# A change to a kernel

A Trainium2 kernel in Tile. Each change is traced through the code before it is run; then its result is given, and at the end why.

## The inputs

From the reference program:

~~~python
D_MODEL = 1024
BATCH = 1
SEQ = 512
DEPTH = 1
DEC_BATCH = 8
DEC_SEQ = 4
PAST_LEN = 4096
PAGE_SIZE = 128
BR_WIDTH = D_MODEL
N_BRANCH = 4
SSD_HEAD_DIM = 64
SSD_HEADS = BR_WIDTH // SSD_HEAD_DIM
SSD_GROUPS = 2
SSD_STATE = 128
SSD_CONV = 4
SSD_CONV_DIM = BR_WIDTH + 2 * SSD_GROUPS * SSD_STATE
S5_GROUP = 16
S5_GROUPS = BR_WIDTH // S5_GROUP
S5_STATE = 64
ML_HEADS = 4
ML_HEAD_DIM = BR_WIDTH // ML_HEADS
MEM_TOKENS = 256
XA_HEADS = 4
XA_HEAD_DIM = BR_WIDTH // XA_HEADS
CHUNK = 64
EPS = 1e-6
IN_SIZES = (BR_WIDTH, SSD_CONV_DIM, SSD_HEADS, BR_WIDTH, BR_WIDTH, BR_WIDTH, BR_WIDTH, BR_WIDTH,
            ML_HEADS, ML_HEADS, BR_WIDTH, BR_WIDTH, BR_WIDTH, BR_WIDTH, N_BRANCH * D_MODEL)
D_IN = sum(IN_SIZES)
kernel_name = 'hybrid_ssd_s5_mlstm_memxattn_step'
_first_inputs = setup_inputs
_narrow_inputs = setup_inputs
~~~

The reference program's inputs, by name, type and shape:

~~~text
x_prompt: float32 [1, 512, 1024]
x_sample: float32 [8, 4, 1024]
mem_prompt: float32 [1, 256, 1024]
cache_mem_k: float32 [1, 8, 256, 4, 256]
cache_mem_v: float32 [1, 8, 256, 4, 256]
state_ssd_conv: float32 [1, 8, 3, 1536]
state_ssd: float32 [1, 8, 16, 64, 128]
state_s5_re: float32 [1, 8, 64, 64]
state_s5_im: float32 [1, 8, 64, 64]
state_mlstm_c: float32 [1, 8, 4, 256, 256]
state_mlstm_n: float32 [1, 8, 4, 256]
state_mlstm_m: float32 [1, 8, 4]
norm_in: float32 [1, 1024]
w_in: float32 [1, 1024, 15896]
b_gate: float32 [1, 4096]
b_igate: float32 [1, 4]
b_fgate: float32 [1, 4]
ssd_conv_w: float32 [1, 4, 1536]
ssd_conv_b: float32 [1, 1536]
ssd_dt_bias: float32 [1, 16]
ssd_a_log: float32 [1, 16]
ssd_d: float32 [1, 16]
ssd_norm: float32 [1, 1024]
s5_a_re: float32 [1, 64, 64]
s5_a_im: float32 [1, 64, 64]
s5_log_dt: float32 [1, 64]
s5_b_re: float32 [1, 64, 64, 16]
s5_b_im: float32 [1, 64, 64, 16]
s5_c_re: float32 [1, 64, 16, 64]
s5_c_im: float32 [1, 64, 16, 64]
s5_d: float32 [1, 1024]
s5_glu_w: float32 [1, 1024, 1024]
s5_glu_b: float32 [1, 1024]
ml_norm: float32 [1, 4, 256]
mem_norm: float32 [1, 1024]
w_mem_kv: float32 [1, 1024, 2048]
w_down: float32 [1, 4, 1024, 1024]
w_out: float32 [1, 1024, 1024]
final_norm: float32 [1024]
~~~

## The kernel

This version passes the check below. Parts that the changes do not touch are left out, as marked.

~~~python
from contextlib import ExitStack
import concourse.bass as bass
import concourse.tile as tile
from concourse import mybir
from concourse.masks import make_identity
from concourse._compat import with_exitstack
F32 = mybir.dt.float32
F32R = mybir.dt.float32r
AF = mybir.ActivationFunctionType
ALU = mybir.AluOpType
AX = mybir.AxisListType
PSUM = bass.MemoryType.PSUM
MUL, ADD, SUB, MAX, MIN = ALU.mult, ALU.add, ALU.subtract, ALU.max, ALU.min
P = 128
D = 1024
TP = 512
NB = 8
TS = 32
NT = TP + TS
HALF = NT // 2
NK = D // P
EPS = 1e-6
NEG = -1.0e30
GSQ = (0.7978845608028654 * 0.044715) ** 0.5
C_Z_SSD, C_XBC, C_DT, C_U, C_Z_S5 = 0, 1024, 2560, 2576, 3600
C_Q, C_K, C_V, C_I, C_F, C_O, C_Z_ML = 4624, 5648, 6672, 7696, 7700, 7704, 8728
C_QX, C_ZX, C_G = 9752, 10776, 11800
@with_exitstack
def hybrid_kernel(ctx: ExitStack, tc: tile.TileContext, I, O):
    nc = tc.nc
    V, G, S, T = nc.vector, nc.gpsimd, nc.scalar, nc.tensor
    dma = nc.sync.dma_start
    cst = ctx.enter_context(tc.tile_pool(name="cst", bufs=1))
    wp = ctx.enter_context(tc.tile_pool(name="wp", bufs=2))
    psg = ctx.enter_context(tc.tile_pool(name="psg", bufs=2, space=PSUM))
    pst = ctx.enter_context(tc.tile_pool(name="pst", bufs=4, space=PSUM))
    def ctile(shape, name, dt=F32):
        return cst.tile(shape, dt, name=name, tag=name)
    def bank(name="bk"):
        return pst.tile([P, 512], F32, name=name, tag="bk")
    def bc(ap, axis, n):
        ap = ap.unsqueeze(axis)
        shape = list(ap.shape)
        shape[axis] = n
        return ap.to_broadcast(shape)
    def copy(eng, out, in_):
        if eng is S:
            S.copy(out, in_)
        else:
            eng.tensor_copy(out, in_)
    def tt(eng, out, a, b, op):
        eng.tensor_tensor(out, a, b, op)
    def stt(out, a, s, b, op0, op1):
        V.scalar_tensor_tensor(out, a, s, b, op0, op1)
    def cmul(e1, e2, outr, outi, ar, ai, br, bi, t1, t2):
        tt(e1, outr, ar, br, MUL)
        tt(e2, t1, ai, bi, MUL)
        tt(e1, outr, outr, t1, SUB)
        tt(e2, outi, ar, bi, MUL)
        tt(e1, t2, ai, br, MUL)
        tt(e2, outi, outi, t2, ADD)
    st0 = ctx.enter_context(ExitStack())
    x0 = st0.enter_context(tc.tile_pool(name="x0", bufs=2, side="right", reuse_waits="tile"))
    def load(w):
        raw = wp.tile([P, NK, P], F32, name="raw", tag="raw", bufs=3)
        dma(raw, w.rearrange("(k p) c -> p k c", p=P))
        return raw
    def wcols(c0):
        return I["w_in"][0][:, c0:c0 + P]
    xn, qraw = [], []
    QL = (2, 3, 4)
    nrow = x0.tile([P, D], F32, name="nrow", tag="nrow", bufs=1)
    for c in range(5):
        xt = x0.tile([P if c < 4 else TS, D], F32, name="xt", tag=f"xt{c}", bufs=1)
# ... lines 75 to 90 left out
    def exp_pow(out, x):
        p = x.shape[0]
        e = ecol[0:p, :]
        while len(e.shape) < len(x.shape):
            e = e.unsqueeze(1)
        tt(G, out, e.to_broadcast(list(x.shape)), x, ALU.pow)
    def rsqrt_col(out, ss, scale):
        p, n = ss.shape
        G.tensor_scalar(out, ss, scale, EPS, MUL, ADD)
        tt(G, out, out, nhalf[0:p, :].to_broadcast([p, n]), ALU.pow)
    mneg = ctile([P, P], "mneg")
    G.memset(mneg, 0.0)
    G.affine_select(out=mneg, in_=mneg, pattern=[[1, P]], compare_op=ALU.is_ge, fill=NEG, base=0, channel_multiplier=-1)
    mnegs = ctile([TS, NB, 4], "mnegs")
    G.affine_select(out=mnegs, in_=mneg[0:TS, 0:TS].rearrange("p (b t) -> p b t", t=4), pattern=[[-4, NB], [0, 4]],
                    compare_op=ALU.is_ge, fill=NEG, base=0, channel_multiplier=1)
# ... lines 107 to 109 left out
    G.affine_select(out=bmask, in_=bmask, pattern=[[-4, NB], [1, TS]], compare_op=ALU.is_ge, fill=0.0, base=0,
                    channel_multiplier=0)
    G.affine_select(out=bmask, in_=bmask, pattern=[[4, NB], [-1, TS]], compare_op=ALU.is_ge, fill=0.0, base=3,
                    channel_multiplier=0)
    brow = ctile([96, NB], "brow")
    G.memset(brow, 1.0)
    G.affine_select(out=brow[0:TS], in_=brow[0:TS], pattern=[[-4, NB]], compare_op=ALU.is_ge, fill=0.0, base=0,
                    channel_multiplier=1)
    G.affine_select(out=brow[0:TS], in_=brow[0:TS], pattern=[[4, NB]], compare_op=ALU.is_ge, fill=0.0, base=3,
                    channel_multiplier=-1)
# ... lines 120 to 122 left out
    e2f = x0.tile([112, 16], F32, name="e2f", tag="e2f", bufs=1)
# ... lines 124 to 128 left out
    oh = ctile([P, NK, NT], "oh", F32R)
    ol = ctile([P, NK, NT], "ol", F32R)
    kst = [cst.tile([P, 2, NT], F32R, name=f"kst{q}", tag=f"st{q}") for q in range(4)]
    merged = ctile([P, NK, NT], "merged")
    x2, o2 = (xh, xl), (oh, ol)
    ev = ctx.enter_context(tc.tile_pool(name="ev", bufs=2))
    def halves(t):
        return t.rearrange("p (a t) -> p a t", a=2)
    def unit(w, op, perm=False, raw=None, cols=HALF, nh=2, apart=False, later=False, cuts=None):
        if raw is None:
            raw = load(w)
        hi = wp.tile([P, NK, P], F32R, name="whi", tag="whi")
        lo = wp.tile([P, NK, P], F32R, name="wlo", tag="wlo")
        rv, hv, lv = raw, hi, lo
        if perm:
            rv = raw.rearrange("p k (g c) -> p k g c", c=16)
            hv = hi.rearrange("p k (c g) -> p k g c", g=8)
            lv = lo.rearrange("p k (c g) -> p k g c", g=8)
        S.copy(hv, rv)
        tt(V, lv, rv, hv.bitcast(F32), SUB)
        ps = psg.tile([P, 2, 512], F32, name="pu", tag="pu")
        xhi, xlo = op
        def part(rng):
            for k in range(NK):
                for wt, xt, first in ((hi, xhi, k == 0), (hi, xlo, False), (lo, xhi, False)):
                    last = k == NK - 1 and wt is lo
                    for a in rng:
                        c0, c1 = cuts[a] if cuts else (a * cols, (a + 1) * cols)
                        T.matmul(ps[:, a, 0:c1 - c0], wt[:, k, :], xt[:, k, c0:c1], start=first, stop=last)
        if later:
            return ps, part
        for rng in ([(a,) for a in range(nh)] if apart else (range(nh),)):
            part(rng)
        return ps
    def zgate(pool, c0, tag="zz", bufs=None):
        pu = unit(wcols(c0), x2)
        z = pool.tile([P, NT], F32, name="zz", tag=tag, bufs=bufs)
        S.activation(halves(z), pu[:, :, 0:HALF], AF.Tanh, scale=0.5)
        stt(halves(z), halves(z), 1.0, pu[:, :, 0:HALF], ADD, MUL)
        return z
    def put(hv, lv, v, scale):
        S.activation(hv, v, AF.Copy, scale=scale)
        stt(lv, v, scale, hv.bitcast(F32), MUL, SUB)
    def take(src, scale):
        for i in range(NK):
            put(oh[:, i, :], ol[:, i, :], src[i], scale)
    def gate_down(k, first=False):
        gq = []
        for i in range(NK + 2):
            if i < NK:
                pg = unit(wcols(C_G + k * D + i * P), x2)
                g = ev.tile([P, NT], F32, name="gt", tag="gt")
                S.activation(halves(g), pg[:, :, 0:HALF], AF.Tanh, scale=0.5, bias=colh("b_gate", k * NK + i))
                gq.append(g)
                yield
            if i < 1:
                continue
            if i > NK:
                return
            g = gq[i - 1]
            pd = unit(I["w_down"][0, k][:, (i - 1) * P:i * P], o2)
            if first:
                stt(halves(merged[:, i - 1, :]), halves(g), 1.0, pd[:, :, 0:HALF], ADD, MUL)
            else:
                stt(halves(g), halves(g), 1.0, pd[:, :, 0:HALF], ADD, MUL)
                tt(G, merged[:, i - 1, :], merged[:, i - 1, :], g, ADD)
            yield i
    def step(gen, n=1):
        for _ in range(n):
            next(gen, None)
    early = []
    EC, NE, ECUT = 1, 2, ((0, 256), (256, NT))
    for c in range(5):
        n = P if c < 4 else TS
        sq = x0.tile([P, D], F32, name="sq", tag="sq")
        ss = x0.tile([P, 1], F32, name="ss", tag="ss")
        S.activation(sq[0:n], xn[c], AF.Square, accum_out=ss[0:n])
        r = x0.tile([P, 1], F32, name="r", tag="r")
# ... lines 207 to 230 left out
    xp0 = xp0c.enter_context(tc.tile_pool(name="xp0", bufs=1, side="left", reuse_waits="tile"))
    rowA = xp0.tile([116, P], F32, name="rowA", tag="rowA")
# ... lines 233 to 250 left out
    rowB = xp0.tile([40, P], F32, name="rowB", tag="rowB")
# ... lines 252 to 260 left out
    def col(nm, i):
        o = offs[nm] + i
        return colA[:, o:o + 1]
    def colh(nm, i):
        o = offs[nm] + i
        return colH[:, o:o + 1]
    xp0c.close()
    xac = ExitStack()
    xa = xac.enter_context(tc.tile_pool(name="xa", bufs=1, side="right", reuse_waits="tile"))
    krow = [kst[i // 2][:, i % 2, 0:512].rearrange("p (r m) -> p r m", r=2) for i in range(NK)]
    vh, vl = (xa.tile([P, 2, D], F32R, name=n, tag=n) for n in ("vh", "vl"))
    qs = xa.tile([P, 8, TS], F32, name="qxs", tag="qxs")
    zs = xa.tile([P, 8, TS], F32, name="zxs", tag="zxs")
# ... lines 274 to 287 left out
    xm = xmc.enter_context(tc.tile_pool(name="xm", bufs=1, side="right", reuse_waits="tile"))
    mh = xm.tile([P, NK, 256], F32R, name="mh", tag="mh")
    mlo = xm.tile([P, NK, 256], F32R, name="mlo", tag="mlo")
    xm0c = ExitStack()
    xm0 = xm0c.enter_context(tc.tile_pool(name="xm0", bufs=1, side="right", reuse_waits="tile"))
    for c in range(2):
        xt = xm0.tile([P, D], F32, name="mt", tag="mt", bufs=2)
        dma(xt, I["mem_prompt"][0, c * P:(c + 1) * P, :])
        sc = xm0.tile([P, 2], F32, name="msc", tag="msc")
        sq = xm0.tile([P, D], F32, name="msq", tag="msq")
        S.activation(sq, xt, AF.Square, accum_out=sc[:, 0:1])
# ... lines 299 to 301 left out
        for hb in range(2):
# ... lines 303 to 307 left out
            f = xm0.tile([P, 4, P], F32, name="mf", tag="mf")
# ... lines 309 to 313 left out
        pu = unit(wcols(C_QX + i * P), x2)
# ... lines 315 to 317 left out
    def mem_units():
        for i in range(16):
            pu = unit(I["w_mem_kv"][0][:, i * P:(i + 1) * P], (mh, mlo), cols=256, nh=1)
            src = xm.tile([P, 256], F32, name="vfm", tag="vfm", bufs=2)
# ... lines 322 to 329 left out
            mo = xm.tile([P, 2, P], F32, name="mo", tag="mo", bufs=2)
# ... lines 331 to 338 left out
    mflat = merged.rearrange("p k t -> p (k t)")
    moff = [0]
    def mtemp(n):
        moff[0] += n
        assert moff[0] <= NK * NT
        return mflat[:, moff[0] - n:moff[0]]
# ... lines 345 to 364 left out
    xk = xmc.enter_context(tc.tile_pool(name="xk", bufs=2, side="right", reuse_waits="tile"))
    pacc = pst.tile([P, 512], F32, name="pacc3", tag="bk")
    for b in range(NB):
        step(mu, 2)
        qm = xk.tile([P, 8, TS], F32, name="qmx", tag="qmx")
        tt(G, qm, qs, bc(bmask[:, b, :], 1, 8), MUL)
        kb = xk.tile([P, 2, D], F32, name="kb", tag="kb")
# ... lines 372 to 374 left out
        for h in range(4):
            kt_ = xk.tile([P, 2, 256], F32, name="kbt", tag="kbt")
# ... lines 377 to 386 left out
    xv = xac.enter_context(tc.tile_pool(name="xv", bufs=2, side="right", reuse_waits="tile"))
    xp = xac.enter_context(tc.tile_pool(name="xh", bufs=1, side="right", reuse_waits="tile"))
    sc = xv.tile([P, 2], F32, name="xss", tag="xss")
    V.tensor_reduce(sc[:, 0:1], pacc[:, 0:256], AX.X, MAX)
    V.tensor_scalar(sc[:, 0:1], sc[:, 0:1], -1.0 / 16.0, None, MUL)
    ps_ = xv.tile([P, 256], F32, name="pss", tag="pss", bufs=1)
# ... lines 393 to 398 left out
    pts = xv.tile([P, 2, P], F32, name="pts", tag="pts", bufs=1)
    V.tensor_copy(pts.rearrange("p m t -> p (m t)"), pb[:, 0:256])
    def heads_():
        for h in range(4):
            qrow = slice(2 * h, 2 * h + 2)
            qx = (oh[:, qrow], ol[:, qrow])
            pr_ = xp.tile([P, 4, 256], F32, name="prb", tag="prb", bufs=2)
            sc = xp.tile([P, 8], F32, name="xsc", tag="xsc", bufs=2)
# ... lines 407 to 423 left out
            ph, pl = (xp.tile([P, 2, TP], F32R, name=n, tag=n) for n in ("ph", "pl"))
# ... lines 425 to 430 left out
            for dt in range(2):
                pb = bank("ppv")
                es = slice(h * 256 + dt * P, h * 256 + (dt + 1) * P)
                for m in range(2):
                    for j, (v_, p_) in enumerate(((vh, ph), (vh, pl), (vl, ph))):
                        T.matmul(pb, v_[:, m, es], p_[:, m, :], start=m == 0 and j == 0, stop=m == 1 and j == 2)
                zz = zgate(xp, C_ZX + h * 256 + dt * P)
                yield
                V.tensor_copy(zs[:, 2 * h + dt, :], zz[:, TP:NT])
                y = zz[:, 0:TP]
                tt(V, y, y, pb, MUL)
                put(oh[:, 2 * h + dt, 0:TP], ol[:, 2 * h + dt, 0:TP], y, 0.5)
    s5c = ExitStack()
    s5 = s5c.enter_context(tc.tile_pool(name="s5", bufs=1, side="left", reuse_waits="tile"))
    NV = 80
    def pt_(shape, name, dt=F32):
        return s5.tile(shape, dt, name=name, tag=name)
# ... lines 448 to 462 left out
    def s5_setup():
# ... lines 464 to 474 left out
        are, aim, adr, adi = (ac[:, i, :] for i in range(4))
# ... lines 476 to 478 left out
        MAGIC = 12582912.0
# ... lines 480 to 560 left out
        yield
        pd = bank("pd")
        T.transpose(pd[0:16, 0:64], sdg, ident[0:64, 0:64])
        V.tensor_copy(d16, pd[0:16, 0:64])
    hd = heads_()
    pacc = pst.tile([P, 512], F32, name="pacc4", tag="bk")
    def s5_rot(q):
        er, ei = ev_[q][:, 0], ev_[q][:, 1]
        G.memset(er[:, :, :, 0:1], 1.0)
        G.memset(ei[:, :, :, 0:1], 0.0)
        for m in range(6):
            n = 1 << m
            t1, t2 = (mflat[:, (2 * q + i) * 256:(2 * q + i) * 256 + 8 * n].rearrange("p (f a k) -> p f a k", f=2, a=4) for i in range(2))
            wm = tuple(bc(pw8[:, ri, m, 8 * q:8 * q + 8].rearrange("p (f a) -> p f a", a=4), 3, n) for ri in range(2))
            cmul(G, G, er[:, :, :, n:2 * n], ei[:, :, :, n:2 * n], er[:, :, :, 0:n], ei[:, :, :, 0:n], *wm, t1, t2)
    su = s5_setup()
    for b in range(NB):
        step(hd)
        step(su, 2)
        pm = xv.tile([P, 8, TS], F32, name="pmx", tag="qmx")
        tt(G, pm, pts.rearrange("p m (h t) -> p (m h) t", h=4), bc(bmask[:, b, :], 1, 8), MUL)
        for m in range(2):
            vb = xv.tile([P, D], F32, name="vb", tag="vb")
            dma(vb, I["cache_mem_v"][0, b, m * P:(m + 1) * P].rearrange("p h d -> p (h d)"))
            for h in range(4):
                T.matmul(pacc[32 * h:32 * h + 32, 0:256], pm[:, 4 * m + h, :], vb[:, h * 256:(h + 1) * 256],
                         start=b == 0 and m == 0, stop=b == 7 and m == 1, tile_position=(0, 32 * h))
    step(hd, 16)
    step(su, 4)
    stp = [cst.tile([P, 2, NT], F32, name=f"st{q}", tag=f"st{q}") for q in range(4)]
    stag = [stp[i // 2][:, i % 2] for i in range(NK)]
    ev_ = [t[:, :, 0:512].rearrange("p f (r a k) -> p r f a k", r=2, a=4) for t in stp]
    for q in range(4):
        s5_rot(q)
    os2 = xv.tile([P, 256], F32, name="os2", tag="pss", bufs=1)
    V.tensor_copy(os2, pacc[:, 0:256])
# ... lines 597 to 599 left out
    yv = xv.tile([P, 8, TS], F32, name="yvx", tag="yvx", bufs=1)
    for dt in range(2):
        tt(V, yv.rearrange("p (h a) t -> p a h t", a=2)[:, dt], pb[:, dt * P:(dt + 1) * P].rearrange("p (h t) -> p h t", h=4),
           zs.rearrange("p (h a) t -> p a h t", a=2)[:, dt], MUL)
    put(oh[:, :, TP:NT], ol[:, :, TP:NT], yv, 0.5)
    xac.close()
    gd = gate_down(3, first=True)
    s5d = s5c.enter_context(tc.tile_pool(name="s5d", bufs=2, space=bass.MemoryType.DRAM))
    s5r = s5c.enter_context(tc.tile_pool(name="s5r", bufs=1, side="right", reuse_waits="tile"))
    kds = [s5d.tile([16, 8, 240], F32, name=f"kd{i}", tag=f"kd{i}", bufs=1) for i in range(2)]
    kz = s5r.tile([16, 8, P], F32, name="kz", tag="kt")
# ... lines 611 to 613 left out
    def s5_in(f):
        pu = unit(wcols(C_U + f * P), x2, perm=True)
        uf = s5r.tile([P, 8, NV], F32, name="uf", tag="uf", bufs=1)
        G.memset(uf[:, 4:8, 0:8], 0.0)
        G.memset(uf[:, 0:4, 72:80], 0.0)
        S.copy(uf[:, :, 8:42], pu[:, 0, 0:272].rearrange("p (k s) -> p s k", s=8))
        S.copy(uf[:, :, 42:72], pu[:, 1, 0:240].rearrange("p (k s) -> p s k", s=8))
        us = pu[:, 1, 240:272].rearrange("p (b t) -> p t b", t=4)
        V.tensor_copy(uf[:, 0:4, 0:8], us)
        V.tensor_copy(uf[:, 4:8, 72:80], us)
        U = s5r.tile([P, 8, NV], F32, name="U", tag="U", bufs=2)
        ud = s5d.tile([8, P, NV], F32, name="ud", tag="ud")
        dma(ud.rearrange("q p k -> p q k")[:, ::-1], uf)
        dma(U, ud.rearrange("q (c g) k -> (q c) g k", g=8))
        return U
    def s5_mats(f):
        gs = slice(4 * f, 4 * f + 4)
        def e4(a, m):
            return bc(a[:, 0:m, gs].rearrange("p l a -> p a l"), 3, 16)
        bm = s5r.tile([P, 2, 4, 8, 16], F32, name="bm", tag="bm")
        q1 = s5r.tile([P, 4, 9, 16], F32, name="q1", tag="sc1")
        q2 = s5r.tile([P, 4, 9, 16], F32, name="q2", tag="sc2")
        bbrf, bbif = bc(bbr[:, gs, :], 2, 8), bc(bbi[:, gs, :], 2, 8)
        cmul(V, G, bm[:, 0], bm[:, 1], e4(pwr, 8), e4(pwi, 8), bbrf, bbif, q1[:, :, 0:8, :], q2[:, :, 0:8, :])
        bt = s5r.tile([P, 2, 4, P], F32, name="bt", tag="bt")
        for ri in range(2):
            pb = bank("pbt")
            for a in range(4):
                T.transpose(pb[:, a * P:(a + 1) * P], bm[:, ri, a].rearrange("p l c -> p (l c)"), ident)
            copy(S if ri else V, bt[:, ri].rearrange("p a n -> p (a n)"), pb)
        cm = s5r.tile([P, 8, 9, 16], F32, name="cm", tag="cm", bufs=2)
        cmv = cm.rearrange("p (a b) l c -> p a b l c", b=2)
        ctrf, ctif = bc(ctr[:, gs, :], 2, 9), bc(cti[:, gs, :], 2, 9)
        q1 = s5r.tile([P, 4, 9, 16], F32, name="q1", tag="sc1")
        q2 = s5r.tile([P, 4, 9, 16], F32, name="q2", tag="sc2")
        tt(G, q1, e4(pwr, 9), ctrf, MUL)
        tt(V, q2, e4(pwi, 9), ctif, MUL)
        for g2 in range(2):
            pr = slice(64 * g2, 64 * g2 + 64)
            tt(V, cmv[0:64, :, g2], q1[pr], q2[pr], SUB)
        q1 = s5r.tile([P, 4, 9, 16], F32, name="q1", tag="sc1")
        q2 = s5r.tile([P, 4, 9, 16], F32, name="q2", tag="sc2")
        tt(G, q1, e4(pwi, 9), ctrf, MUL)
        tt(G, q2, e4(pwr, 9), ctif, MUL)
        for g2 in range(2):
            pr = slice(64 * g2, 64 * g2 + 64)
            stt(cmv[64:128, :, g2], q1[pr], -1.0, q2[pr], MUL, SUB)
        bbs = s5r.tile([P, 4, 2, 16], F32, name="bbs", tag="bbs")
        for ri, src in enumerate((bbr, bbi)):
            for g2 in range(2):
                V.tensor_copy(bbs[64 * ri:64 * ri + 64, :, g2, :], src[64 * g2:64 * g2 + 64, gs])
        pk = bank("pk")
        for g2 in range(2):
            for a in range(4):
                T.matmul(pk[32 * a:32 * a + 16, g2 * P:(g2 + 1) * P], bbs[:, a, g2, :],
                         cm[:, 2 * a + g2, 0:8, :].rearrange("p l c -> p (l c)"), start=True, stop=True,
                         tile_position=(0, 32 * a))
        kt = s5r.tile([16, 8, P], F32, name="kt", tag="kt")
        for a in range(4):
            copy(S if a % 2 else V, kt[:, 2 * a:2 * a + 2, :].rearrange("p g x -> p (g x)"), pk[32 * a:32 * a + 16, 0:256])
        dk = s5r.tile([16, 8, 16], F32, name="dk", tag="bbs")
        tt(G, dk, bc(ident[0:16, 0:16], 1, 8), bc(d16[:, 8 * f:8 * f + 8], 2, 16), MUL)
        tt(G, kt[:, :, 0:16], kt[:, :, 0:16], dk, ADD)
        kd = kds[f % 2]
        dma(kd[:, :, 112:240], kt)
        tp = s5r.tile([P, 8, P], F32, name="tp", tag="tp", bufs=2)
        dma(tp, bass.AP(tensor=kd.tensor, offset=kd.offset, ap=[[16, 8], [8 * 240, 16], [240, 8], [1, P]]))
        return bt, cm, tp, ev_[f // 2][:, :, f % 2]
    def s5_scan(f, U, bt, E):
# ... lines 683 to 691 left out
        gr = s5r.tile([P, 4, 64], F32, name="gr", tag="gr")
        gi = s5r.tile([P, 4, 64], F32, name="gi", tag="gi")
        t1 = s5r.tile([P, 4, 64], F32, name="t1", tag="t1")
        t2 = s5r.tile([P, 4, 64], F32, name="t2", tag="t2")
# ... lines 696 to 705 left out
        hs_ = s5r.tile([P, 8, 73], F32, name="hs", tag="hs")
        hsv = hs_.rearrange("p (a b) k -> p a b k", b=2)
        G.memset(hs_[:, :, 8:9], 0.0)
        t1 = s5r.tile([P, 4, 64], F32, name="t1", tag="t1")
        t2 = s5r.tile([P, 4, 64], F32, name="t2", tag="t2")
        t3 = s5r.tile([P, 4, 64], F32, name="t3", tag="t3")
        t4 = s5r.tile([P, 4, 64], F32, name="t4", tag="t4")
# ... lines 713 to 724 left out
        t1 = s5r.tile([P, NB, 4], F32, name="s1", tag="t1")
        t2 = s5r.tile([P, NB, 4], F32, name="s2", tag="t2")
# ... lines 727 to 731 left out
    def s5_y(f, U, cm, tp, hs_):
        yj = s5r.tile([P, 8, 72], F32, name="yj", tag="uf")
        for hb in range(2):
            py = bank("py")
            for g4 in range(4):
                g = 4 * hb + g4
                o = py[:, g4 * 72:(g4 + 1) * 72]
                T.matmul(o, tp[:, g, :], U[:, g, 0:72], start=True, stop=False)
                T.matmul(o, cm[:, g, 1:9, :].rearrange("p l c -> p (l c)"), hs_[:, g, 0:72], start=False, stop=True)
            S.copy(yj[:, 4 * hb:4 * hb + 4, :].rearrange("p g k -> p (g k)"), py[:, 0:288])
        yt = s5r.tile([P, 8, 72], F32, name="yt", tag="yt")
        yd = s5d.tile([P, 8, 72], F32, name="yd", tag="yd")
        dma(yd, yj)
        dma(yt, yd.rearrange("(j c) g k -> (c g) j k", c=16))
        return yt
    def s5_out(f, yt):
        pn = [bank("pn0"), bank("pn1")]
        T.matmul(pn[0][:, 0:272], permid, yt[:, :, 8:42].rearrange("p j k -> p k j"), start=True, stop=True)
        T.matmul(pn[1][:, 0:240], permid, yt[:, :, 42:72].rearrange("p j k -> p k j"), start=True, stop=True)
        T.matmul(pn[1][:, 240:272], permid, yt[:, 0:4, 0:8].rearrange("p j b -> p b j"), start=True, stop=True)
        for a in range(2):
            y = pn[a][:, 0:HALF]
            ga = stag[f][:, a * HALF:(a + 1) * HALF]
            S.activation(ga, y, AF.Square, scale=GSQ)
            stt(ga, ga, 0.7978845608028654, y, ADD, MUL)
            S.activation(ga, ga, AF.Tanh)
            stt(ga, ga, 1.0, y, ADD, MUL)
    us_, mt_, yt = [s5_in(0)], s5_mats(0), None
    step(gd)
    us_.append(s5_in(1))
    step(gd)
    for f in range(8):
        bt, cm, tp, E = mt_
# ... lines 765 to 769 left out
        yt = s5_y(f, us_[f], cm, tp, hs_)
        if f < 6:
            us_.append(s5_in(f + 2))
        step(gd, (1, 2, 2, 2, 2, 1, 2, 2)[f])
    s5_out(7, yt)
    ph = bank("pho")
    T.transpose(ph[0:64, 0:P], hp, ident)
    ho = [s5r.tile([P, 4, P], F32, name="ho", tag=t) for t in ("sc1", "sc2")]
# ... lines 778 to 785 left out
    s5c.close()
    step(gd, 16)
    mid = ctx.enter_context(tc.tile_pool(name="mid", bufs=1, side="right", reuse_waits="tile"))
    def mtile(shape, name, dt=F32):
        return mid.tile(shape, dt, name=name, tag=name)
    AM = mtile([48, NT], "AM", F32R)
# ... lines 792 to 795 left out
    def glu(gl):
# ... lines 797 to 800 left out
        for i in range(NK):
            pg = unit(I["s5_glu_w"][0][:, i * P:(i + 1) * P], o2)
            sg = gl.tile([P, NT], F32, name="sg", tag="sg")
# ... lines 804 to 810 left out
    with tc.tile_pool(name="sd", bufs=1, side="right", reuse_waits="tile") as sd:
        def dtile(shape, name, dt=F32):
            return sd.tile(shape, dt, name=name, tag=name)
        def head_pair(pool, j):
            hp2 = pool.tile([112, 2, 64], F32R, name="hp2", tag="hp2")
            V.tensor_copy(hp2, bc(e2[:, 2 * j:2 * j + 2], 2, 64))
            return hp2.rearrange("p h q -> p (h q)")
        glp = tc.tile_pool(name="glp", bufs=1, side="left", reuse_waits="tile")
# ... lines 819 to 821 left out
        raw = wp.tile([P, NK, P], F32, name="raw", tag="raw", bufs=3)
# ... lines 823 to 825 left out
        pu = unit(None, x2, raw=raw)
# ... lines 827 to 835 left out
        BC = dtile([P, 4, NT], "BC")
# ... lines 837 to 841 left out
        AH = dtile([112, NT], "AH", F32R)
        dec = dtile([P, 128], "dec")
        sdpc = ExitStack()
        sdp = sdpc.enter_context(tc.tile_pool(name="sdp", bufs=1, side="right", reuse_waits="tile"))
        TM = sdp.tile([P, 4, P], F32, name="TM", tag="TM")
        btok = sdp.tile([P, 4, 2, P], F32, name="btok", tag="btok")
        cbT = sdp.tile([P, 2, TP], F32, name="cbT", tag="cbT")
        decP = dec[:, 0:64].rearrange("p (c h) -> p c h", c=4)
        decS = dec[:, 64:128].rearrange("p (j b) -> p j b", j=8)
        def rows():
            with tc.tile_pool(name="sx", bufs=1, side="left", reuse_waits="tile") as sx:
                smask = sx.tile([16, NT], F32, name="smask", tag="smask")
# ... lines 854 to 856 left out
                X = sx.tile([96, NT], F32, name="spX", tag="spX")
                e = sx.tile([96, NT], F32, name="spe", tag="spe")
                z = sx.tile([96, NT], F32, name="spz", tag="spz")
                q = sx.tile([96, NT], F32, name="spq", tag="spq")
                sp = sx.tile([96, NT], F32, name="sp", tag="sp")
                V.tensor_scalar(halves(X), pu[0:96, :, 0:HALF], bcol[:, 0:1], bcol[:, 1:2], ADD, MUL)
                irow = sx.tile([4, NT], F32, name="irow", tag="irow")
# ... lines 864 to 880 left out
                lfrow = sx.tile([4, NT], F32, name="lfrow", tag="lfrow")
                V.tensor_scalar(lfrow, sp[64:68, :], -1.0, None, MUL)
                RS = sx.tile([P, NT], F32, name="RS", tag="RS")
# ... lines 884 to 888 left out
                la = sx.tile([16, NT], F32, name="la", tag="spX")
                V.tensor_scalar(la, sp[0:16], nega, -1.0, MUL, MUL)
                acs = sx.tile([16, NT], F32, name="acs", tag="acs")
# ... lines 892 to 895 left out
                tl = sx.tile([16, NT], F32, name="tl", tag="spe")
# ... lines 897 to 903 left out
                eacs = sx.tile([16, NT], F32, name="eacs", tag="spz")
                S.activation(eacs, acs, AF.Exp)
                for o, src in ((0, acs), (64, eacs)):
                    S.copy(AH[o:o + 16], src)
                    hs = sx.tile([16, NT], F32, name="hs", tag="spq")
# ... lines 909 to 911 left out
                dd = sx.tile([16, 4, 16], F32, name="dd", tag="dd")
# ... lines 913 to 928 left out
                d0 = sx.tile([4, NT], F32, name="d0", tag="spX")
                d1 = sx.tile([4, NT], F32, name="d1", tag="spe")
                V.tensor_copy(d0, lfrow)
                V.tensor_copy(d1, irow)
                m0 = sx.tile([4, 12], F32, name="m0", tag="m0")
                mt = sx.tile([4, NB], F32, name="mt", tag="mt")
# ... lines 935 to 939 left out
                mrow = sx.tile([4, NT], F32, name="mrow", tag="spz")
                V.tensor_tensor_scan(mrow, d0, d1, 0.0, ADD, MAX)
                yield
                brw = sx.tile([4, NT], F32, name="brw", tag="spq")
# ... lines 944 to 947 left out
                MR = sx.tile([P, NT], F32, name="MR", tag="RS")
                G.memset(MR, 0.0)
                yield
                bs = sx.tile([4, NT], F32, name="bs", tag="sp")
                tt(V, bs, irow, brw, SUB)
                V.tensor_copy(MR[0:4], bs)
                am = sx.tile([4, NT], F32, name="am", tag="spX")
# ... lines 955 to 957 left out
                wi_ = sx.tile([4, NT], F32, name="wi_", tag="irow")
                we = sx.tile([4, NT], F32, name="we", tag="lfrow")
# ... lines 960 to 973 left out
                dm = sx.tile([4, 12, 4], F32, name="dm", tag="dd")
# ... lines 975 to 996 left out
        srp = tc.tile_pool(name="sdr", bufs=2, side="right", reuse_waits="tile")
        sr = srp.__enter__()
        for q in range(3):
            cvr = sr.tile([24, 512], F32, name="cvr", tag="M", bufs=1)
# ... lines 1001 to 1005 left out
        CW = 572
        def conv(ct):
            pu = unit(wcols(C_XBC + ct * P), x2)
            R = sr.tile([P, CW], F32, name="cR", tag="cR")
# ... lines 1010 to 1016 left out
            y = sr.tile([P, CW], F32, name="cY", tag="cY", bufs=1)
# ... lines 1018 to 1024 left out
        def samp(t):
            return t[:, 515:571].rearrange("p (b s) -> p b s", s=7)[:, :, 0:4]
# ... lines 1027 to 1044 left out
        gd = gate_down(1)
        for j in range(8):
            g = j // 4
            R, y = conv(j)
            x = sr.tile([P, TP], F32, name="xj", tag="xj", bufs=1)
# ... lines 1050 to 1056 left out
            xd = sr.tile([P, 4, 2, 64], F32, name="xd", tag="xd", bufs=1)
            xe = sr.tile([P, 4, 2, 64], F32, name="xe", tag="xe", bufs=1)
# ... lines 1059 to 1061 left out
            M = sr.tile([P, 2, TP], F32, name="M", tag="M", bufs=1)
# ... lines 1063 to 1076 left out
            Y = sr.tile([P, TP], F32, name="Y", tag="Y", bufs=1)
# ... lines 1078 to 1081 left out
            SS = sr.tile([P, 4, P], F32, name="SS", tag="SS", bufs=1)
# ... lines 1083 to 1089 left out
            fo = sr.tile([P, P], F32, name="fo", tag="fo")
# ... lines 1091 to 1098 left out
            ea = sr.tile([P, 3 * P], F32, name="ea", tag="ea", bufs=1)
# ... lines 1100 to 1109 left out
        for q in range(3):
# ... lines 1111 to 1113 left out
            cvo = sr.tile([27, 512], F32, name="cvo", tag="M", bufs=1)
# ... lines 1115 to 1119 left out
        srp = tc.tile_pool(name="sds", bufs=2, side="right", reuse_waits="tile")
        sr = srp.__enter__()
        mqp = tc.tile_pool(name="mlq", bufs=1, side="left", reuse_waits="tile")
        mq = mqp.__enter__()
        qs, ks, vs = (mq.tile([P, 8, TS], F32, name=n, tag=n) for n in ("qs", "ks", "vs"))
        def ml_qkv(h, dst):
            for t, keep, c0, sc in zip(dst, (qs, ks, vs), (C_Q, C_K, C_V), (1.0, 1.0 / 16.0, 1.0)):
                for dt in range(2):
                    pu = unit(wcols(c0 + h * 256 + dt * P), x2)
                    S.mul(halves(t[:, dt]), pu[:, :, 0:HALF], sc)
                    if dt == 0:
                        yield
                V.tensor_copy(keep[:, 2 * h:2 * h + 2, :], t[:, :, TP:NT])
                yield
        bstk = sr.tile([96, 2, P], F32R, name="bstk", tag="bstk", bufs=1)
        cbs = sr.tile([TS, 2, TS], F32, name="cbs", tag="cbs", bufs=1)
        for g in range(2):
# ... lines 1137 to 1139 left out
            bf = sr.tile([TS, P], F32, name="bf", tag="bf", bufs=1)
# ... lines 1141 to 1145 left out
        Ms = sr.tile([TS, 16, TS], F32, name="Ms", tag="Ms", bufs=1)
# ... lines 1147 to 1154 left out
        xds = sr.tile([TS, 16, 64], F32, name="xds", tag="xds", bufs=1)
        xeh = sr.tile([96, 8, P], F32R, name="xeh", tag="xeh", bufs=1)
        for hb in range(2):
# ... lines 1158 to 1162 left out
            xef = sr.tile([TS, 8, 64], F32, name="xef", tag="rsc", bufs=1)
# ... lines 1164 to 1169 left out
        pacc = pst.tile([P, 512], F32, name="pacc", tag="bk")
        qkv = [mq.tile([P, 2, NT], F32, name=n, tag=n) for n in ("qh", "kh", "vh")]
        qg = ml_qkv(0, qkv)
        for b in range(NB):
# ... lines 1174 to 1176 left out
            bm = sr.tile([96, 2, P], F32R, name="bmk", tag="bmk")
            V.tensor_scalar(bm, bstk.bitcast(F32), brow[:, b:b + 1], None, MUL)
            cmk = sr.tile([P, 2, TS], F32, name="cmk", tag="cmk")
            tt(V, cmk, BC[:, 2:4, TP:NT], bc(bmask[:, b, :], 1, 2), MUL)
            for hb in range(2):
                so = sr.tile([P, 4, P], F32, name="so", tag="so", bufs=4)
                dma(so, I["state_ssd"][0, b, 8 * hb:8 * hb + 8].rearrange("(j h) q n -> (h q) j n", h=2))
                sT = sr.tile([P, 4, P], F32, name="sT", tag="sT")
# ... lines 1185 to 1200 left out
        py = bank("pys")
        for qd in range(4):
            yis = sr.tile([TS, 4, 64], F32, name="yis", tag="bmk")
# ... lines 1204 to 1211 left out
        ys = sr.tile([P, 8, TS], F32, name="ys", tag="ys", bufs=1)
# ... lines 1213 to 1221 left out
        gd = gate_down(0)
# ... lines 1223 to 1227 left out
        rc = sr.tile([P, 5], F32, name="rc", tag="rc", bufs=1)
# ... lines 1229 to 1235 left out
        rsc = sr.tile([P, NT], F32, name="rsc", tag="rsc", bufs=1)
# ... lines 1237 to 1244 left out
    mlp = tc.tile_pool(name="mls", bufs=1, side="right", reuse_waits="tile")
    ml = mlp.__enter__()
    os_, zs2 = (ml.tile([P, 8, TS], F32, name=n, tag=n) for n in ("os", "zs2"))
    nfin = ml.tile([P, 8], F32, name="nfin", tag="nfin")
    CE = 258
    with tc.tile_pool(name="mlr", bufs=1, side="right", reuse_waits="tile") as mr:
        for h in range(4):
            qh, kh, vh = qkv
            if h < 3:
                qkv = [(mq if h % 2 else mr).tile([P, 2, NT], F32, name=n, tag=n) for n in ("qh", "kh", "vh")]
# ... lines 1255 to 1259 left out
            W = mr.tile([P, TP], F32, name="W", tag="W")
# ... lines 1261 to 1270 left out
            Wh, Wl = (mr.tile([P, TP], F32R, name=n, tag=n) for n in ("Wh", "Wl"))
            S.copy(Wh, W)
            tt(V, Wl, W, Wh.bitcast(F32), SUB)
            num = mr.tile([P, 4, CE], F32, name="num", tag="num")
            cc = None
            for c in range(4):
# ... lines 1277 to 1281 left out
                kth, ktl = (mr.tile([P, 256], F32R, name=n, tag=n, bufs=2) for n in ("kth", "ktl"))
                vth, vtl = (mr.tile([P, CE], F32R, name=n, tag=n, bufs=2) for n in ("vth", "vtl"))
# ... lines 1284 to 1298 left out
                cn = mr.tile([P, 2, CE], F32, name="cc", tag="cc", bufs=2)
# ... lines 1300 to 1311 left out
            den = mr.tile([P, 4], F32, name="den", tag="den")
# ... lines 1313 to 1317 left out
            to = mr.tile([P, 2, NT], F32, name="to", tag="to")
            sq = mr.tile([P, TP], F32, name="sqm", tag="sqm")
            for dt in range(2):
# ... lines 1321 to 1330 left out
                else:
                    s2 = mr.tile([P, TP], F32, name="sq2", tag="W")
# ... lines 1333 to 1337 left out
            rc = mr.tile([P, 4], F32, name="rcm", tag="rcm")
# ... lines 1339 to 1343 left out
            for dt in range(2):
                zz = zgate(mr, C_Z_ML + h * 256 + dt * P)
                V.tensor_copy(zs2[:, 2 * h + dt, :], zz[:, TP:NT])
                y = to[:, dt, 0:TP]
                stt(y, y, colB[:, 2 * h + dt:2 * h + dt + 1], zz[:, 0:TP], MUL, MUL)
                tt(V, stag[2 * h + dt][:, 0:TP], y, pr, MUL)
    with tc.tile_pool(name="mss", bufs=1, side="right", reuse_waits="tile") as ms:
        def stile(shape, name, dt=F32):
            return ms.tile(shape, dt, name=name, tag=name)
# ... lines 1353 to 1355 left out
        kf = ms.tile([TS, 4, 256], F32, name="kf", tag="km")
# ... lines 1357 to 1398 left out
        pacc = pst.tile([P, 512], F32, name="pacc2", tag="bk")
        for b in range(NB):
            qm = ms.tile([P, 8, TS], F32, name="qm", tag="qm", bufs=2)
            tt(G, qm, qs, bc(bmask[:, b, :], 1, 8), MUL)
            km = ms.tile([96, D], F32R, name="km", tag="km")
            V.tensor_scalar(km, k3.bitcast(F32), brow[:, b:b + 1], None, MUL)
            for hb in range(2):
                cb = ms.tile([P, 4, CE], F32, name="cb", tag="cb", bufs=5)
# ... lines 1407 to 1442 left out
        S.activation(hv, hf, AF.Square, accum_out=sc[:, 1:2])
# ... lines 1444 to 1449 left out
        for h in range(4):
            tt(V, stp[h][:, :, TP:NT], ph[:, 0:256].rearrange("p (d h t) -> p h d t", d=2, h=4)[:, h], zs2[:, 2 * h:2 * h + 2], MUL)
        step(gd, 17)
        gd = gate_down(2)
        step(gd, 2)
    mlp.__exit__(None, None, None)
    mqp.__exit__(None, None, None)
    take(stag, 0.25)
    with tc.tile_pool(name="fo", bufs=1, side="right", reuse_waits="tile") as fo:
        mhi = [cst.tile([P, 2, NT], F32R, name=f"mh{q}", tag=f"st{q}") for q in range(4)]
        mlo = fo.tile([P, NK, NT], F32R, name="mlo", tag="mlo")
        for i in gd:
            if i:
                put(mhi[(i - 1) // 2][:, (i - 1) % 2], mlo[:, i - 1], merged[:, i - 1, :], 0.5)
        slots = []
        for n in ("xh", "xl", "oh", "ol"):
            t = cst.tile([P, 4, NK, P], F32R, name="w" + n, tag=n)
            slots += [t[:, q] for q in range(4)]
        fg = fo.tile([P, D], F32, name="fg", tag="fg")
        dma(fg, I["final_norm"].rearrange("(o d) -> o d", o=1).to_broadcast([P, D]))
        xrb, xr4, xra = (fo.tile([P, n, D], F32, name=f"xr{n}", tag=t) for n, t in ((2, "xrb"), (1, "xr4"), (2, "xra")))
        xfb, xf4 = (fo.tile([P, n, D], F32, name=f"xf{n}", tag=t) for n, t in ((2, "xfb"), (1, "xf4")))
        def rows_of(io, c):
            return io[0][0, c * P:(c + 1) * P, :] if c < 4 else io[1].rearrange("b t d -> (b t) d")
        for t, c0, n in ((xrb, 2, 2), (xr4, 4, 1), (xra, 0, 2)):
            for c in range(n):
                dma(t[:, c] if c0 < 4 else t[0:TS, c], rows_of((I["x_prompt"], I["x_sample"]), c0 + c))
        ss = fo.tile([P, 5, NK], F32, name="fss", tag="fss")
        G.memset(ss, 1.0)
        sc = fo.tile([P, 5], F32, name="fsc", tag="fsc")
        def product(t0, t1, i):
# ... lines 1481 to 1486 left out
            pu = psg.tile([P, 2, 512], F32, name="pu", tag="pu")[:, 0, 0:w]
# ... lines 1488 to 1491 left out
            o = fo.tile([P, 288], F32, name="of", tag="of", bufs=2)
# ... lines 1493 to 1495 left out
        def finish(t0, groups, i, o):
            end = t0 == 0 and i == NK - 1
            cols = slice(i * P, (i + 1) * P)
            for c0, c1, xr, xf in groups:
                pb = bank("pot")
                n = P if c1 < 5 else TS
                for c in range(c0, c1):
                    T.transpose(pb[0:n, (c - c0) * P:(c - c0 + 1) * P], o[:, c * P - t0:c * P - t0 + n], ident)
                v = xr[0:n, :, cols]
                tt(V, v, v, pb[0:n, 0:(c1 - c0) * P].rearrange("p (c d) -> p c d", c=c1 - c0), ADD)
                for c in range(c0, c1):
                    sq = fo.tile([P, P], F32, name="fsq", tag="fsq", bufs=4)
                    S.activation(sq[0:n], xr[0:n, c - c0, cols], AF.Square, accum_out=ss[0:n, c, i:i + 1])
                tt(V if end else G, xf[0:n, :, cols], v, bc(fg[0:n, cols], 1, c1 - c0), MUL)
        def norm_out(groups):
            c0, c1 = groups[0][0], groups[-1][1]
            V.tensor_reduce(sc[:, c0:c1], ss[:, c0:c1], AX.X, ADD)
            rsqrt_col(sc[:, c0:c1], sc[:, c0:c1], 1.0 / D)
            for h in (slice(0, 512), slice(512, D)):
                for g0, g1, _, xf in groups:
                    n = P if g1 < 5 else TS
                    for c in range(g0, g1):
                        v = xf[0:n, c - g0, h]
                        if c % 2:
                            S.activation(v, v, AF.Copy, scale=sc[0:n, c:c + 1])
                        else:
                            V.tensor_scalar(v, v, sc[0:n, c:c + 1], None, MUL)
                        dma(rows_of(O, c)[:, h], v)
        groups = ((2, 4, xrb, xfb), (4, 5, xr4, xf4))
        prev = None
        for i in range(2 * NK):
            t0, t1 = (256, NT) if i < NK else (0, 256)
            o = product(t0, t1, i % NK)
            if prev:
                finish(*prev)
            if i == NK:
                norm_out(groups)
                groups = ((0, 2, xra, fo.tile([P, 2, D], F32, name="xf0", tag="xrb")),)
# ... lines 1534 to 1536 left out
_INS = ['x_prompt', 'x_sample', 'mem_prompt', 'cache_mem_k', 'cache_mem_v', 'state_ssd_conv', 'state_ssd',
        'state_s5_re', 'state_s5_im', 'state_mlstm_c', 'state_mlstm_n', 'state_mlstm_m', 'norm_in', 'w_in',
        'b_gate', 'b_igate', 'b_fgate', 'ssd_conv_w', 'ssd_conv_b', 'ssd_dt_bias', 'ssd_a_log', 'ssd_d',
        'ssd_norm', 's5_a_re', 's5_a_im', 's5_log_dt', 's5_b_re', 's5_b_im', 's5_c_re', 's5_c_im', 's5_d',
        's5_glu_w', 's5_glu_b', 'ml_norm', 'mem_norm', 'w_mem_kv', 'w_down', 'w_out', 'final_norm']
_OUTS = [((1, 512, 1024), 'float32'), ((8, 4, 1024), 'float32'), ((1, 1, 256, 4, 256), 'float32'),
         ((1, 1, 256, 4, 256), 'float32'), ((1, 1, 3, 1536), 'float32'), ((1, 1, 16, 64, 128), 'float32'),
# ... lines 1544 to 1547 left out
def kernel(**inputs):
# ... lines 1549 to 1555 left out
    for name in _INS:
        a = _np.ascontiguousarray(inputs[name])
        arrays[f"in_{name}_dram"] = a
        ins[name] = nc.dram_tensor(f"in_{name}_dram", a.shape, _mybir.dt.from_np(a.dtype), kind="ExternalInput").ap()
    for i, (shape, dtype) in enumerate(_OUTS):
        dt = _mybir.dt.from_np(_np.dtype(dtype))
        outs.append(nc.dram_tensor(f"out_{i}_dram", shape, dt, kind="ExternalOutput").ap())
# ... lines 1563 to 1567 left out
~~~

## The check

Each version is built for the chip and then run in the instruction-level simulator with its race detector on. The run must end, and the outputs must be finite and agree with the reference within bounds. A version can fail by a data race, a semaphore race, a deadlock, NaN or inf, wrong values, a read of memory that it has not written, or a refusal by the build. The simulator fills memory that was never written with NaN and refuses most reads of bytes that still belong to an earlier tile. Tile gives a tile its slot at its first write; tiles of one tag take their slots in the order in which the code first writes them, while other ready work may be reordered; a deadlock over slots is found when the kernel is built.

## Change 1, to the kernel above

~~~diff
--- before.py
+++ after.py
@@ -172,27 +172,28 @@
     def take(src, scale):
         for i in range(NK):
             put(oh[:, i, :], ol[:, i, :], src[i], scale)
-    def gate_down(k, first=False):
+    def gate_down(k, first=False, ahead=2, place=None):
         gq = []
-        for i in range(NK + 2):
-            if i < NK:
-                pg = unit(wcols(C_G + k * D + i * P), x2)
-                g = ev.tile([P, NT], F32, name="gt", tag="gt")
-                S.activation(halves(g), pg[:, :, 0:HALF], AF.Tanh, scale=0.5, bias=colh("b_gate", k * NK + i))
-                gq.append(g)
-                yield
-            if i < 1:
-                continue
-            if i > NK:
-                return
-            g = gq[i - 1]
-            pd = unit(I["w_down"][0, k][:, (i - 1) * P:i * P], o2)
+        def gate(i):
+            pg = unit(wcols(C_G + k * D + i * P), x2)
+            g = place(i) if place else ev.tile([P, NT], F32, name="gt", tag="gt")
+            S.activation(halves(g), pg[:, :, 0:HALF], AF.Tanh, scale=0.5, bias=colh("b_gate", k * NK + i))
+            gq.append(g)
+        for i in range(ahead):
+            gate(i)
+            yield
+        for i in range(NK):
+            g = gq[i]
+            pd = unit(I["w_down"][0, k][:, i * P:(i + 1) * P], o2)
             if first:
-                stt(halves(merged[:, i - 1, :]), halves(g), 1.0, pd[:, :, 0:HALF], ADD, MUL)
+                stt(halves(merged[:, i, :]), halves(g), 1.0, pd[:, :, 0:HALF], ADD, MUL)
             else:
                 stt(halves(g), halves(g), 1.0, pd[:, :, 0:HALF], ADD, MUL)
-                tt(G, merged[:, i - 1, :], merged[:, i - 1, :], g, ADD)
-            yield i
+                tt(G, merged[:, i, :], merged[:, i, :], g, ADD)
+            yield i + 1
+            if i + ahead < NK:
+                gate(i + ahead)
+                yield
     def step(gen, n=1):
         for _ in range(n):
             next(gen, None)
@@ -434,7 +435,7 @@
                 for m in range(2):
                     for j, (v_, p_) in enumerate(((vh, ph), (vh, pl), (vl, ph))):
                         T.matmul(pb, v_[:, m, es], p_[:, m, :], start=m == 0 and j == 0, stop=m == 1 and j == 2)
-                zz = zgate(xp, C_ZX + h * 256 + dt * P)
+                zz = zgate(xp, C_ZX + h * 256 + dt * P, bufs=2)
                 yield
                 V.tensor_copy(zs[:, 2 * h + dt, :], zz[:, TP:NT])
                 y = zz[:, 0:TP]
@@ -570,7 +571,11 @@
         G.memset(ei[:, :, :, 0:1], 0.0)
         for m in range(6):
             n = 1 << m
-            t1, t2 = (mflat[:, (2 * q + i) * 256:(2 * q + i) * 256 + 8 * n].rearrange("p (f a k) -> p f a k", f=2, a=4) for i in range(2))
+            if q < 1:
+                ts_ = [mflat[:, (2 * q + i) * 256:(2 * q + i) * 256 + 8 * n] for i in range(2)]
+            else:
+                ts_ = [s5r.tile([P, 8 * n], F32, name="rt", tag=t) for t in ("sc1", "sc2")]
+            t1, t2 = (t.rearrange("p (f a k) -> p f a k", f=2, a=4) for t in ts_)
             wm = tuple(bc(pw8[:, ri, m, 8 * q:8 * q + 8].rearrange("p (f a) -> p f a", a=4), 3, n) for ri in range(2))
             cmul(G, G, er[:, :, :, n:2 * n], ei[:, :, :, n:2 * n], er[:, :, :, 0:n], ei[:, :, :, 0:n], *wm, t1, t2)
     su = s5_setup()
@@ -590,7 +595,7 @@
     stp = [cst.tile([P, 2, NT], F32, name=f"st{q}", tag=f"st{q}") for q in range(4)]
     stag = [stp[i // 2][:, i % 2] for i in range(NK)]
     ev_ = [t[:, :, 0:512].rearrange("p f (r a k) -> p r f a k", r=2, a=4) for t in stp]
-    for q in range(4):
+    for q in range(1):
         s5_rot(q)
     os2 = xv.tile([P, 256], F32, name="os2", tag="pss", bufs=1)
     V.tensor_copy(os2, pacc[:, 0:256])
@@ -767,10 +772,13 @@
             mt_ = s5_mats(f + 1)
         if f > 0:
             s5_out(f - 1, yt)
+        step(gd)
         yt = s5_y(f, us_[f], cm, tp, hs_)
         if f < 6:
             us_.append(s5_in(f + 2))
-        step(gd, (1, 2, 2, 2, 2, 1, 2, 2)[f])
+        step(gd, (0, 1, 1, 1, 1, 0, 1, 1)[f])
+        if f % 2 == 0 and f // 2 + 1 in range(1, 4):
+            s5_rot(f // 2 + 1)
     s5_out(7, yt)
     ph = bank("pho")
     T.transpose(ph[0:64, 0:P], hp, ident)
@@ -1342,7 +1350,7 @@
             for c in range(4):
                 T.matmul(pr[:, c * P:(c + 1) * P], rc[:, c:c + 1].to_broadcast([P, P]), ident, start=True, stop=True)
             for dt in range(2):
-                zz = zgate(mr, C_Z_ML + h * 256 + dt * P)
+                zz = zgate(mr, C_Z_ML + h * 256 + dt * P, bufs=2)
                 V.tensor_copy(zs2[:, 2 * h + dt, :], zz[:, TP:NT])
                 y = to[:, dt, 0:TP]
                 stt(y, y, colB[:, 2 * h + dt:2 * h + dt + 1], zz[:, 0:TP], MUL, MUL)
@@ -1450,17 +1458,19 @@
         for h in range(4):
             tt(V, stp[h][:, :, TP:NT], ph[:, 0:256].rearrange("p (d h t) -> p h d t", d=2, h=4)[:, h], zs2[:, 2 * h:2 * h + 2], MUL)
         step(gd, 17)
-        gd = gate_down(2)
-        step(gd, 2)
+        gsl = [mq.tile([P, 2, NT], F32, name="g" + n, tag=n) for n in ("qh", "kh", "vh")]
+        gd = gate_down(2, ahead=8, place=lambda i: ev.tile([P, NT], F32, name="gt", tag="gt") if i < 2 else gsl[i // 2 - 1][:, i % 2])
+        step(gd, 8)
     mlp.__exit__(None, None, None)
+    take(stag, 0.25)
+    fop = tc.tile_pool(name="fml", bufs=1, side="right", reuse_waits="tile")
+    mlo = fop.__enter__().tile([P, NK, NT], F32R, name="mlo", tag="mlo")
+    mhi = [cst.tile([P, 2, NT], F32R, name=f"mh{q}", tag=f"st{q}") for q in range(4)]
+    for i in gd:
+        if i:
+            put(mhi[(i - 1) // 2][:, (i - 1) % 2], mlo[:, i - 1], merged[:, i - 1, :], 0.5)
     mqp.__exit__(None, None, None)
-    take(stag, 0.25)
     with tc.tile_pool(name="fo", bufs=1, side="right", reuse_waits="tile") as fo:
-        mhi = [cst.tile([P, 2, NT], F32R, name=f"mh{q}", tag=f"st{q}") for q in range(4)]
-        mlo = fo.tile([P, NK, NT], F32R, name="mlo", tag="mlo")
-        for i in gd:
-            if i:
-                put(mhi[(i - 1) // 2][:, (i - 1) % 2], mlo[:, i - 1], merged[:, i - 1, :], 0.5)
         slots = []
         for n in ("xh", "xl", "oh", "ol"):
             t = cst.tile([P, 4, NK, P], F32R, name="w" + n, tag=n)
@@ -1534,6 +1544,7 @@
             prev = (t0, groups, i % NK, o)
         finish(*prev)
         norm_out(groups)
+    fop.__exit__(None, None, None)
 _INS = ['x_prompt', 'x_sample', 'mem_prompt', 'cache_mem_k', 'cache_mem_v', 'state_ssd_conv', 'state_ssd',
         'state_s5_re', 'state_s5_im', 'state_mlstm_c', 'state_mlstm_n', 'state_mlstm_m', 'norm_in', 'w_in',
         'b_gate', 'b_igate', 'b_fgate', 'ssd_conv_w', 'ssd_conv_b', 'ssd_dt_bias', 'ssd_a_log', 'ssd_d',
~~~

### Trace

1. The hunks, in order.
- `gate_down`: new loop form, with `ahead` and `place`. Touches PSUM `pu`, tag `gt`, `merged`, `o2`.
- `heads_`: tag `zz` in pool `xh` goes from one slot to two.
- `s5_rot`: scratch for q >= 1 moves from `mflat` to `s5r` tags `sc1`, `sc2`.
- The early rotation loop shrinks from four trips to one.
- Main S5 loop: one `step(gd)` moves before `s5_y`, and rotations 1..3 go at the end of trips 0, 2, 4.
- mLSTM: tag `zz` in pool `mlr` gets two slots.
- Tail: `gsl` in pool `mlq` tags `qh`, `kh`, `vh`; eight gates ahead; `take` moves; new pool `fml` holds `mlo`; `mhi` and the put loop move out of `fo`.
- `fop.__exit__` at the end.

2. Does the default `gate_down` keep its sequence? Old: gate 0, gate 1, down 0 (yield 1), gate 2, down 1, up to gate 7, down 6, down 7 (yield 8). New with `ahead=2`: gates 0 and 1, then trip i=0 does down 0, `yield i + 1` = 1, then gate 2. Trip 5 does down 5 and gate 7; trips 6 and 7 have `i + ahead < NK` false and do downs only. Both have 8 + 8 = 16 yields. Gate 2 takes the slot of gate 0 in `gt`, whose last reader (the `stt`, or the Pool add) is traced before it. The sequence is identical, so callers with `step(gd, 16)` or 17 still exhaust it.

3. Do the step counts still match? Before the loop there are 2. The old tuple sums to 14. The new code has 8 single steps plus 0+1+1+1+1+0+1+1 = 6, also 14. `step(gd, 0)` is an empty loop. Moving a step before `s5_y` puts a `pu` matmul group between `s5_out` and `s5_y`; it shares no bank with `bk`, since `psg` and `pst` are separate pools. `o2` is read by downs of branch 3 and is not rewritten before `step(gd, 16)`.

4. Who writes `ev_[q]` before `s5_scan` reads it? `E` for f is `ev_[f // 2][:, :, f % 2]`. Rotation 0 runs before the loop. The condition `f % 2 == 0 and f // 2 + 1 in range(1, 4)` gives q=1 after f=0, q=2 after f=2, q=3 after f=4, and f=6 gives 4, excluded. First scans are f=2, 4, 6. `s5_mats(f + 1)` returns only a view, and even at f=1 the rotation 1 is already traced. Each read therefore follows its write.

5. Could a late rotation overwrite gelu results? `stag[f]` is `stp[f // 2][:, f % 2]`, the same bytes as `E` of f. Rotation 1 at the end of f=0 writes `stp[1]`; by then no `s5_out` has run, since `f > 0` guards it. Rotation 2 at the end of f=2 writes `stp[2]`; outputs so far are `stag[0]` and `stag[1]`. Rotation 3 at the end of f=4 writes `stp[3]`; outputs reach `stag[3]`. The first output into `stp[3]` is `s5_out(6)` in trip 7. No overlap.

6. Is the scratch legal? For q >= 1 the old scratch in `mflat` would meet `merged` rows written by `gate_down(3, first=True)`, so the move is needed, and q=0 keeps `mflat` elements 0..511 before any gate step. New tiles are `[P, 8 * n]`, at most 256 fp32 = 1024 bytes, inside slots of 4*9*16*4 = 2304 bytes. For m=0, 8 elements split f=2, a=4, k=1. In `cmul` `t1` is written, read once, then `t2`; both are free before the next m asks for the slots. `q1`/`q2` of the previous `s5_mats` have had their last reads traced, and `ho` comes later. `s5r` is bound before q=1 runs, and q=0 never names it. All rotation operands are SBUF, as Pool needs; the Trainium skill's PSUM page bars it only from PSUM.

7. Does `pw8` survive until rotation 3? It is read with `8 * q:8 * q + 8`. Its allocation is in left-out lines. The visible persistent operands of the loop (`pwr`, `bbr`) are used after branch 3 begins writing `merged`; `pw8` being in the same pool is not printed. Nothing printed places it in `mflat`, so this stays a residual risk.

8. Do the wider `zz` tags break order or space? Each adds 544*4 = 2176 bytes. More slots loosen the waits within the `zz` tag; each `zz` is still read after its own writes. For `mlr` the printed tiles with the large constants come close to the limit: `xh, xl, oh, ol` 69632, `st` 17408, `merged` 17408, `wp` 28672, `ev` 4352, `mlq` 16128, `mls` 2080, `mlr` 46432 with the added slot, about 202112 bytes. The limit is about 208 KiB = 212992. Small constants and `mid` are left out, so the total cannot be formed.

9. Tail: are the eight gates placed soundly? Gates 0 and 1 use `gt`. Gate 2 goes to `gsl[0][:, 0]`, gate 5 to `gsl[1][:, 1]`, gate 7 to `gsl[2][:, 1]`. Each slice is `[P, NT]`, as `halves` needs. The tags' earlier tenants in `mlq` were the first `qkv` and the h=1 allocation used by h=2; h=3 uses `mr` tiles, and both were finished when the `mlr` block closed. `qs` in `mlq` has its own tag. The slots free without needing anything later, so no cycle forms.

10. Are downs after `take`? `step(gd, 8)` stops at the eighth gate's yield, so no down of branch 2 has run. `gate_down(0)` is exhausted by `step(gd, 17)`, so `take` may replace `oh`/`ol`. Then `for i in gd` gets 1..8, and the puts fill all eight rows of `mhi` and `mlo`. `mhi` in `st{q}` is first written after `take` traced its reads of `stag`; the slot waits on those.

11. Pool nesting: the right side closes `mss`, then `mls`, then opens `fml`, then `fo`; `fo` closes before `fop`. On the left `mlq` closes after the put loop, its last reader. `mlo` at 17408 bytes now overlaps `mlq`, but `mls` and the larger `mss` (`cb` alone is 5*4128 = 20640) are already gone. Inside `fo`, `fml` plus `fo` holds what `fo` held. `product` still finds `mhi` and `mlo` as names of the kernel function.

12. Weighing: no printed line yields a race, unwritten read or slot cycle. The riskiest new access is rotation q into `stp[q]` beside `stag`, closed by rotation 3 being traced at f=4 while `s5_out(6)` comes at f=7. What remains is the unseen home of `pw8` and the space in `mlr`. The forecast is a pass.

Verdict before the run: it passes the check (chance of passing: 77 in 100).

### Result

The version passed the check.

## Why change 1 passed

A near version deadlocked:

~~~text
DeadlockException: Deadlock detected!
Tile gt_15521 (needed by I-15522, InstActivation from kernel.py::180) is waiting for a slot of tag 'gt' (without tag= or offset=, a tile's tag is its name) of pool 'ev' (bufs=2); all of that tag's slots are held by gt_15289, gt_15405.
Tile pu_15645 (needed by I-15646, InstMatmult from kernel.py::157) is waiting for a slot of tag 'pu' (without tag= or offset=, a tile's tag is its name) of pool 'psg' (bufs=2); all of that tag's slots are held by pu_15472, pu_15588.
[cut]
~~~

From that version to this one (the hunks that bear on the fault; 5 others are left out):

~~~diff
--- before.py
+++ after.py
@@ -1453,6 +1460,6 @@
         step(gd, 17)
         gsl = [mq.tile([P, 2, NT], F32, name="g" + n, tag=n) for n in ("qh", "kh", "vh")]
-        gd = gate_down(2, ahead=4, place=lambda i: ev.tile([P, NT], F32, name="gt", tag="gt") if i < 2 or i >= 4 else gsl[i // 2 - 1][:, i % 2])
-        step(gd, 4)
+        gd = gate_down(2, ahead=8, place=lambda i: ev.tile([P, NT], F32, name="gt", tag="gt") if i < 2 else gsl[i // 2 - 1][:, i % 2])
+        step(gd, 8)
     mlp.__exit__(None, None, None)
     take(stag, 0.25)
~~~

The easiest place to break was slot order in `gate_down`. A gate takes a `gt` slot, and only the down unit that reads that gate frees it; `gt` has `bufs=2`.

The near version used `ahead=4`, with `ev.tile` for `i < 2 or i >= 4`. Its order was gates 0 to 3, down 0, gate 4, down 1, gate 5, down 2, gate 6, down 3, gate 7, down 4. Gates 4 and 5 reuse the slots that downs 0 and 1 freed. Gate 6 then needs the slot of gate 4, which only down 4 frees, and down 4 comes later.

The message fits. `gt_15521`, likely gate 6, waits on `gt_15289` and `gt_15405`, likely gates 4 and 5. `pu_15472` and `pu_15588` are likely the PSUM tiles of gates 6 and 7, unread while those gates lack a `gt` slot. `pu_15645`, likely down 4, then cannot start. That closes the cycle.

The passing version has `ahead=8` and places gates 2 to 7 in `gsl`. `if i + ahead < NK` is never true, so no gate follows a down. Branch 2 uses `gt` only for gates 0 and 1. In the other calls `ahead=2`, so gate i+2 follows down i, which frees its slot.

The deciding rule is first writes of a tag in code order, which the check's text states, and a slot held until its tile's last use; the message shows only which tiles hold the slots.

On a chip. No chip run of this version is shown, and a pass in the simulator leaves that open.

The trace in hindsight. The forecast was right. Steps 2 and 9 decided it: step 2 pairs gate 2 with the slot of gate 0, and step 9 places the eight gates. Neither says that `ahead=8` leaves no gate inside the down loop, and step 12 names the rotations as the riskiest access instead.

Step 5, "the same bytes as `E` of f": `E` covers the first 512 of 544 columns, so its order argument still holds. Step 8, "`mlr` 46432": the printed tiles sum to 46464 with `den` and `rcm`, 16 bytes each, and the partial total is 202144.

Steps 7 and 8 rested on left-out lines. The pass settles both for the simulator: `pw8` still gave right values for the late rotations, and the added `zz` slot fits.

To carry over. When a generator issues producers ahead of consumers, list for each producer inside the consumer loop which earlier tile's slot it takes, and check that the consumer freeing that slot is written before it, including tiles that it holds meanwhile in other pools such as `pu`.
